# A change to a kernel

A Trainium2 kernel in raw Bass. Each change is traced through the code before it is run; then its result is given, and at the end why.

## The inputs

From the reference program:

~~~python
D_MODEL = 1024
BATCH = 1
SEQ = 2048
DEPTH = 1
N_META = 16
HEAD_DIM = 64
N_Q_HEADS = 8
N_KV_HEADS = 2
GROUP = N_Q_HEADS // N_KV_HEADS
ATTN_W = N_Q_HEADS * HEAD_DIM
KV_W = N_KV_HEADS * HEAD_DIM
CONV_W = D_MODEL - ATTN_W
IN_W = ATTN_W + 2 * KV_W + 2 * CONV_W
WINDOW = 128
BLOCK = 128
CONV_K = 31
CONV_PAD = CONV_K // 2
N_EXPERTS = 32
TOP_K = 4
D_FF = D_MODEL
SWIGLU_LIMIT = 7.0
SWIGLU_ALPHA = 1.702
RMS_EPS = 1e-6
LN_EPS = 1e-5
NEG_INF = -1e30
kernel_name = 'hymba_conformer_swa_moe_encoder_layer'
_drawn_inputs = setup_inputs
def setup_inputs(seed: int = 0) -> dict:
    key = jax.random.key(seed)
    ks = jax.random.split(key, 20)
    f = jnp.float32
    nrm = lambda k, s, sc: jax.random.normal(k, s, f) * sc
    return {
        'x': nrm(ks[0], (BATCH, SEQ, D_MODEL), 1.0),
        'meta_tokens': nrm(ks[1], (N_META, D_MODEL), 1.0),
        'norm1_g': 1.0 + nrm(ks[2], (DEPTH, D_MODEL), 0.02),
        'w_in': nrm(ks[3], (DEPTH, D_MODEL, IN_W), D_MODEL ** -0.5),
        'q_norm_g': 1.0 + nrm(ks[4], (DEPTH, HEAD_DIM), 0.02),
        'k_norm_g': 1.0 + nrm(ks[5], (DEPTH, HEAD_DIM), 0.02),
        'attn_sink': nrm(ks[6], (DEPTH, N_Q_HEADS), 0.5),
        'dw_w': nrm(ks[7], (DEPTH, CONV_K, 1, CONV_W), CONV_K ** -0.5),
        'dw_b': nrm(ks[8], (DEPTH, CONV_W), 0.02),
        'conv_ln_g': 1.0 + nrm(ks[9], (DEPTH, CONV_W), 0.02),
        'conv_ln_b': nrm(ks[10], (DEPTH, CONV_W), 0.02),
        'w_out': nrm(ks[11], (DEPTH, D_MODEL, D_MODEL), D_MODEL ** -0.5),
        'norm2_g': 1.0 + nrm(ks[12], (DEPTH, D_MODEL), 0.02),
        'router_w': nrm(ks[13], (DEPTH, D_MODEL, N_EXPERTS), D_MODEL ** -0.5),
        'router_b': nrm(ks[14], (DEPTH, N_EXPERTS), 0.01),
        'w_gate_up': nrm(ks[15], (DEPTH, N_EXPERTS, D_MODEL, 2 * D_FF), D_MODEL ** -0.5),
        'b_gate_up': nrm(ks[16], (DEPTH, N_EXPERTS, 2 * D_FF), 0.02),
        'w_down': nrm(ks[17], (DEPTH, N_EXPERTS, D_FF, D_MODEL), D_FF ** -0.5),
        'b_down': nrm(ks[18], (DEPTH, N_EXPERTS, D_MODEL), 0.02),
    }
def setup_inputs(seed=0):
    import zlib
    import numpy as np
    out = dict(_drawn_inputs(seed))
    spreads = {}
    factors = {'q_norm_g': 3.853,
     'k_norm_g': 4.099,
     'attn_sink': 137.625,
     'b_gate_up': 5.484,
     'b_down': 6.321}
    for name, (base, spread) in spreads.items():
        noise = np.random.default_rng([zlib.crc32(name.encode()), seed]).standard_normal(out[name].shape)
        drawn = base * np.exp(spread * noise) if base else spread * noise
        out[name] = __import__('jax').numpy.asarray(drawn.astype(out[name].dtype))
    for name, factor in factors.items():
        out[name] = (out[name] * factor).astype(out[name].dtype)
    return out
~~~

## The kernel

This version passes the check below. Parts that the changes do not touch are left out, as marked.

~~~python
from contextlib import ExitStack
import concourse.bass as bass
from concourse import mybir
F32 = mybir.dt.float32
F32R = mybir.dt.float32r
I32 = mybir.dt.int32
U32 = mybir.dt.uint32
ALU = mybir.AluOpType
ACT = mybir.ActivationFunctionType
AX_X = mybir.AxisListType.X
ds = bass.ds
P = 128
D = 1024
KD = D // P
SEQ = 2048
META = 16
L = META + SEQ
TILES = SEQ // P
HEAD = 64
N_Q = 8
N_KV = 2
GROUP = N_Q // N_KV
ATTN = N_Q * HEAD
KV = N_KV * HEAD
QK = ATTN + KV
CONV = D - ATTN
CC = CONV // P
IN_W = ATTN + 2 * KV + 2 * CONV
TAPS = 31
PAD = 16
BAND = 3 * P
KEYS = META + BAND
EXPERTS = 32
TOP = 4
FF = D
PASS = 384
REGION = -(-SEQ // PASS) * PASS
SLOTS = EXPERTS * REGION
ROWS = SEQ * TOP
PT = PASS // P
WIDTHS = list(range(192, PASS + 1, 32))
MAX_PASSES = (SEQ * TOP + EXPERTS * (PASS - 1)) // PASS
TABLE = 64
RMS_EPS = 1e-6
LN_EPS = 1e-5
NEG = -1e30
LIMIT = 7.0
ALPHA = 1.702
# ... lines 49 to 54 left out
    def __init__(self, eng, sem):
        self.eng, self.sem, self.base, self.n = eng, sem, 0, 0
    def begin(self, base):
        self.base, self.n = base, 0
# ... lines 59 to 80 left out
def build(nc, a, out, stop=None):
    k = Kernel()
    k.nc, k.a, k.out = nc, a, out
    k.hn = nc.dram_tensor("hn_rows", [SEQ, D], F32, kind="Internal").ap()
    k.h2 = nc.dram_tensor("h2_rows", [SEQ, D], F32, kind="Internal").ap()
    k.slot_list = nc.dram_tensor("slot_list", [SLOTS, 2], I32, kind="Internal").ap()
    k.y = [nc.dram_tensor(f"expert_rows{s}", [ROWS, D // 2], F32, kind="Internal").ap() for s in range(2)]
    k.table = nc.dram_tensor("pass_table", [TABLE, 4], I32, kind="Internal").ap()
    with ExitStack() as whole:
        k.ident = whole.enter_context(nc.sbuf_tensor("ident", [P, P], F32))
        k.eps = whole.enter_context(nc.sbuf_tensor("eps", [P, 2], F32))
        k.gates = whole.enter_context(nc.sbuf_tensor("gates", [P, TILES, TOP], F32))
        k.count = whole.enter_context(nc.sbuf_tensor("count", [P, EXPERTS], F32))
        k.tab = whole.enter_context(nc.sbuf_tensor("tab", [1, TABLE * 4], I32))
        with ExitStack() as front:
            def keep(name, shape, dt=F32):
                return front.enter_context(nc.sbuf_tensor(name, shape, dt))
            k.qT = keep("qT", [P, GROUP, SEQ])
            k.conv = keep("conv", [P, CC, L])
            with ExitStack() as mixer:
                def keep2(name, shape, dt=F32):
                    return mixer.enter_context(nc.sbuf_tensor(name, shape, dt))
# ... lines 103 to 121 left out
def project(k):
    nc, a = k.nc, k.a
    PAIR = 2 * P
    ITERS = 1 + SEQ // PAIR
    with ExitStack() as ctx:
        def sb(name, shape, dt=F32):
            return ctx.enter_context(nc.sbuf_tensor("project_" + name, shape, dt))
        def sem(name):
            return ctx.enter_context(nc.semaphore("project_" + name))
# ... lines 131 to 148 left out
        tp = ctx.enter_context(nc.psum_tensor("project_tp", [P, 2, 512], F32))
        q_ps = ctx.enter_context(nc.psum_tensor("project_q_ps", [P, ATTN], F32))
        kv_ps = ctx.enter_context(nc.psum_tensor("project_kv_ps", [P, 512], F32))
        u_ps = ctx.enter_context(nc.psum_tensor("project_u_ps", [P, CC, 2, PAIR], F32))
# ... lines 153 to 180 left out
        def rows(n, s):
            return a["meta_tokens"] if isinstance(n, int) and n == 0 else x[ds((n - 1) * PAIR + s * P, P), :]
        with nc.Block() as block:
            @block.sync
            def _(sp):
                def load(n, s, w):
                    wait(sp, xn_turned, 2 * (n - 1) + s + 1)
                    sp.dma_start(x_rows[s][0:w, :], rows(n, s)).then_inc(x_loaded[s], 16)
                for s in range(2):
                    load(0, s, META)
                for kk in range(KD):
                    sp.dma_start(w_in[:, kk, :], w_view[:, kk, :]).then_inc(w_loaded, 16)
                with sp.Fori(1, ITERS) as n:
                    for s in range(2):
                        load(n, s, P)
            @block.gpsimd
            def _(pool):
                pool.memset(k.eps[:, 0:1], RMS_EPS).then_inc(eps_ready, 1)
                pool.memset(k.eps[:, 1:2], LN_EPS).then_inc(eps_ready, 1)
                pool.memset(k.ident[:, :], 0.0).then_inc(ident_zeroed, 1)
                pool.wait_ge(ident_zeroed, 1)
                pool.affine_select(out=k.ident[:, :], in_=k.ident[:, :], compare_op=ALU.not_equal,
                                   fill=1.0, base=0, pattern=[[-1, P]], channel_multiplier=1) \
                    .then_inc(ident_ready, 1)
                pool.memset(hc[:, :, 0:PAD], 0.0).then_inc(pads_ready, 1)
                pool.memset(hc[:, :, PAD + L:], 0.0).then_inc(pads_ready, 1)
                pool.memset(k.kT[:, :], 0.0).then_inc(pads_ready, 1)
                pool.memset(k.v[:, :, :], 0.0).then_inc(pads_ready, 1)
# ... lines 209 to 406 left out
def attend(k):
    nc, a = k.nc, k.a
    with ExitStack() as ctx:
        def sb(name, shape, dt=F32):
            return ctx.enter_context(nc.sbuf_tensor("attend_" + name, shape, dt))
        def sem(name):
            return ctx.enter_context(nc.semaphore("attend_" + name))
# ... lines 414 to 431 left out
        s_ps = ctx.enter_context(nc.psum_tensor("attend_s_ps", [P, GROUP, 512], F32))
        pt_ps = ctx.enter_context(nc.psum_tensor("attend_pt_ps", [P, 2, 512], F32))
        o_ps = ctx.enter_context(nc.psum_tensor("attend_o_ps", [P, ATTN], F32))
        ot_ps = ctx.enter_context(nc.psum_tensor("attend_ot_ps", [P, ATTN], F32))
# ... lines 436 to 454 left out
        BLOCKS = TILES
        with nc.Block() as block:
            @block.sync
            def _(sp):
                sp.wait_ge(empty_made, 2)
                sp.dma_start(k.slot_list.rearrange("(p n) two -> p (n two)", p=P),
                             empty[:, :, :].rearrange("p n two -> p (n two)")).then_inc(empty_stored, 16)
                sp.wait_ge(empty_stored, 16)
            @block.gpsimd
            def _(pool):
                pool.memset(empty[:, :, 0:1], 0).then_inc(empty_made, 1)
                pool.memset(empty[:, :, 1:2], ROWS).then_inc(empty_made, 1)
                pool.memset(dist_i[:, 0:META], 0).then_inc(dist_made, 1)
                pool.iota(dist_i[:, META:], pattern=[[1, BAND]], base=-P, channel_multiplier=-1) \
                    .then_inc(dist_made, 1)
                def stage(b):
                    wait(pool, scores_ready, 2 * b)
                    pool.tensor_copy(q_block[:, :, :], k.qT[:, :, ds(b * P, P)]).then_inc(q_staged, 1)
                    pool.tensor_copy(k_band[:, :], k.kT[:, ds(b * P + META, BAND)]).then_inc(q_staged, 1)
                stage(0)
                with pool.Fori(1, BLOCKS) as b:
                    stage(b)
# ... lines 477 to 534 left out
            def _(act):
                act.dma_start(sink[:, :], a["attn_sink"][0:1, :].to_broadcast([P, N_Q])).then_inc(sink_loaded, 16)
                def exps(g, u):
                    act.wait_ge(top_ready, 2 * u + 2)
                    wait(act, probs_turned, GROUP * (u - 1))
                    for i in range(GROUP):
                        nc.scalar.activation(probs[g][:, i, :], scores[g][:, i, :], ACT.Exp,
                                             bias=neg_top[g][:, i:i + 1],
                                             accum_out=total[g][:, i:i + 1]).then_inc(probs_ready, 1)
                    nc.scalar.activation(sink_exp[g][:, :], sink_gap[g][:, :], ACT.Exp).then_inc(exp_done, 1)
                def copies(u):
                    for i in range(0, GROUP, 2):
                        h = u * GROUP + i
                        act.wait_ge(probs_turned, h + 1)
                        wait(act, pT_used, h - 1)
                        nc.scalar.activation(pT[0][:, 0:BAND], pt_ps[:, 0, 0:BAND], ACT.Copy)
                        nc.scalar.activation(pT[0][0:META, BAND:512], pt_ps[0:META, 0, BAND:512], ACT.Copy) \
                          .then_inc(pT_ready[0], 1)
                def store(b):
                    act.wait_ge(o_turned, b + 1)
                    nc.scalar.activation(k.qT[:, :, ds(b * P, P)], ot_ps[:, :].rearrange("p (i t) -> p i t", t=P),
                                         ACT.Copy).then_inc(o_stored, 1)
                act.sem_inc(o_stored, 1)
                exps(0, 0)
                exps(1, 1)
                copies(0)
                with act.Fori(1, BLOCKS) as b:
                    exps(0, 2 * b)
                    copies(2 * b - 1)
                    exps(1, 2 * b + 1)
                    copies(2 * b)
                    store(b - 1)
                copies(2 * BLOCKS - 1)
                store(BLOCKS - 1)
            @block.vector
            def _(dve):
# ... lines 571 to 627 left out
                FIRST, CHAIN = 6, 8
# ... lines 629 to 636 left out
def conv_norm(k):
    nc, a = k.nc, k.a
    SPAN = 512
    with ExitStack() as ctx:
        def sb(name, shape, dt=F32):
            return ctx.enter_context(nc.sbuf_tensor("conv_norm_" + name, shape, dt))
        def sem(name):
            return ctx.enter_context(nc.semaphore("conv_norm_" + name))
# ... lines 645 to 650 left out
        mean_ps = ctx.enter_context(nc.psum_tensor("conv_norm_mean_ps", [P, 2, SPAN], F32))
        var_ps = ctx.enter_context(nc.psum_tensor("conv_norm_var_ps", [P, 2, SPAN], F32))
# ... lines 653 to 663 left out
        def z(i, c=None):
            at = ds(META + i * SPAN, SPAN)
            return k.conv[:, :, at] if c is None else k.conv[:, c, at]
# ... lines 667 to 669 left out
            def _(pool):
                pool.memset(ones[:, :], 1.0 / CONV).then_inc(ones_ready, 1)
            @block.tensor
            def _(pe):
                pe.wait_ge(ones_ready, 1)
                def mean(i, par, m):
                    for c in range(CC):
                        mm = nc.tensor.matmul(mean_ps[:, par, :], ones[:, :], z(i, c), start=c == 0, stop=c == CC - 1)
                    mm.then_inc(mean_ready, 1)
                def variance(i, par, m):
                    pe.wait_ge(squared, i + 1)
                    for c in range(CC):
                        mm = nc.tensor.matmul(var_ps[:, par, :], ones[:, :], side[par][:, c, :],
                                              start=c == 0, stop=c == CC - 1)
                    mm.then_inc(var_ready, 1)
                for i in range(spans):
                    if i < 2:
                        mean(i, i % 2, i // 2)
                for i in range(spans):
                    variance(i, i % 2, i // 2)
                    if i + 2 < spans:
                        pe.wait_ge(centred, i + 1)
                        mean(i + 2, i % 2, i // 2)
            @block.scalar
            def _(act):
                act.dma_start(gain[:, :], a["conv_ln_g"]).then_inc(small_loaded, 16)
                act.dma_start(shift[:, :], a["conv_ln_b"]).then_inc(small_loaded, 16)
                act.wait_ge(small_loaded, 32)
                def square(i):
                    act.wait_ge(centred, i + 1)
                    wait(act, swished, i - 1)
                    nc.scalar.activation(side[i % 2][:, :, :], z(i), ACT.Square).then_inc(squared, 1)
                def sigmoid(i):
                    act.wait_ge(scaled, i + 1)
                    for c in range(CC):
                        nc.scalar.activation(side[i % 2][:, c, :], z(i, c), ACT.Sigmoid, scale=gain[:, c:c + 1],
                                             bias=shift[:, c:c + 1]).then_inc(sigmoid_ready, 1)
                def deviation(i):
                    act.wait_ge(var_ready, i + 1)
                    wait(act, scaled, i - 1)
                    nc.scalar.activation(root[i % 2][:, :], var_ps[:, i % 2, :], ACT.Sqrt, bias=k.eps[:, 1:2]) \
                      .then_inc(root_ready, 1)
                square(0)
                for i in range(spans):
                    if i + 1 < spans:
                        square(i + 1)
                    deviation(i)
                    sigmoid(i)
            @block.vector
            def _(dve):
                chain = Chain(dve, vec_chain)
                dve.wait_ge(small_loaded, 32)
                def centre(i):
                    dve.wait_ge(mean_ready, i + 1)
                    nc.vector.tensor_tensor(z(i), z(i), mean_ps[:, i % 2, :].unsqueeze(1).to_broadcast([P, CC, SPAN]),
                                            ALU.subtract).then_inc(centred, 1)
                def scale(i):
                    dve.wait_ge(root_ready, i + 1)
                    chain.after(nc.vector.reciprocal(inv[i % 2][:, :], root[i % 2][:, :]))
                    nc.vector.tensor_tensor(z(i), z(i), inv[i % 2][:, :].unsqueeze(1).to_broadcast([P, CC, SPAN]),
                                            ALU.mult).then_inc(scaled, 1)
                def swish(i):
                    dve.wait_ge(sigmoid_ready, CC * (i + 1))
                    for c in range(CC):
                        ins = nc.vector.tensor_scalar(z(i, c), z(i, c), gain[:, c:c + 1], shift[:, c:c + 1],
                                                      ALU.mult, ALU.add)
                    chain.after(ins)
                    nc.vector.tensor_tensor(z(i), z(i), side[i % 2][:, :, :], ALU.mult).then_inc(swished, 1)
                centre(0)
                for i in range(spans):
                    if i + 1 < spans:
                        centre(i + 1)
                    scale(i)
                    swish(i)
def route(k):
    nc, a = k.nc, k.a
    with ExitStack() as ctx:
        def sb(name, shape, dt=F32):
            return ctx.enter_context(nc.sbuf_tensor("route_" + name, shape, dt))
        def two(name, shape, dt=F32):
            return [sb(f"{name}{s}", shape, dt) for s in range(2)]
        def sem(name):
            return ctx.enter_context(nc.semaphore("route_" + name))
        def sem2(name):
            return [sem(f"{name}{s}") for s in range(2)]
# ... lines 755 to 759 left out
        before = sb("before", [P, P])
# ... lines 761 to 797 left out
        op_ps = ctx.enter_context(nc.psum_tensor("route_op_ps", [P, D], F32))
        tp_ps = ctx.enter_context(nc.psum_tensor("route_tp_ps", [P, KD, P], F32))
        gb_ps = ctx.enter_context(nc.psum_tensor("route_gb_ps", [P, D], F32))
        lg_ps = ctx.enter_context(nc.psum_tensor("route_lg_ps", [P, 512], F32))
        rk_ps = ctx.enter_context(nc.psum_tensor("route_rk_ps", [P, 512], F32))
# ... lines 803 to 836 left out
        with nc.Block() as block:
            @block.sync
            def _(sp):
                for g in range(N_KV):
                    sp.dma_start(w_out[g * HEAD:(g + 1) * HEAD, 0:GROUP, :], w_attn[g]).then_inc(w_loaded, 16)
                sp.dma_start(w_out[:, GROUP:, :], w_conv).then_inc(w_loaded, 16)
                def load(t, par, m):
                    wait(sp, h2_ready, t - 1)
                    sp.dma_start(x_t[par][:, :], x[ds(t * P, P), :]).then_inc(x_loaded[par], 16)
                def store_hn(t, par, m):
                    sp.wait_ge(hn_ready, t + 1)
                    sp.dma_start(k.hn[ds(t * P, P), :], hn[par][:, :]).then_inc(hn_stored[par], 16)
                def store_h2(t, par, m):
                    sp.wait_ge(h2b_ready, t + 1)
                    sp.dma_start(k.h2[ds(t * P, P), :], h2b[par][:, :]).then_inc(h2b_stored[par], 16)
                def nothing(t, par, m):
                    pass
                pipeline(sp, TILES, [load, store_hn, nothing, store_h2])
                for s in range(2):
                    sp.wait_ge(hn_stored[s], 16 * (TILES // 2))
                    sp.wait_ge(h2b_stored[s], 16 * (TILES // 2))
            @block.gpsimd
            def _(pool):
                pool.memset(ones[:, :], 1.0).then_inc(made, 1)
                pool.iota(col_i[:, :], pattern=[[1, EXPERTS]], base=0, channel_multiplier=0).then_inc(made, 1)
                pool.iota(token_i[:, :], pattern=[[0, 1]], base=0, channel_multiplier=1).then_inc(made, 1)
                pool.iota(choice_i[:, :], pattern=[[1, TOP]], base=0, channel_multiplier=0).then_inc(made, 1)
                pool.wait_ge(made, 4)
                pool.affine_select(out=before[:, :], in_=ones[:, :], compare_op=ALU.is_gt, fill=0.0, base=0,
                                   pattern=[[1, P]], channel_multiplier=-1).then_inc(made_masks, 1)
                def stage(t, par, m):
                    wait(pool, proj_ready, t - 1)
                    pool.tensor_copy(mixed[par][:, 0:GROUP, :], k.qT[:, :, ds(t * P, P)]).then_inc(staged, 1)
                    pool.tensor_copy(mixed[par][:, GROUP:, :], k.conv[:, :, ds(t * P + META, P)]).then_inc(staged, 1)
                def nothing(t, par, m):
                    pass
                def scatter(t, par, m):
                    pool.wait_ge(placed, t + 1)
                    pool.sem_inc(scatter_begun, 1)
                    for j in range(TOP):
                        pool.indirect_dma_start(
                            k.slot_list, bass.IndirectOffsetOnAxis(ap=place_i[par][:, j:j + 1], axis=0),
                            tile_entry[par][:, j, :], None).then_inc(scattered[par], 16)
                pipeline(pool, TILES, [stage, nothing, scatter])
                for s in range(2):
                    pool.wait_ge(scattered[s], 16 * TOP * (TILES // 2))
            @block.scalar
            def _(act):
                act.dma_start(rw[:, :, :], a["router_w"][0].rearrange("(k p) e -> p k e", p=P)).then_inc(small_loaded, 16)
                act.dma_start(rb[:, :], a["router_b"][0:1, :].to_broadcast([P, EXPERTS])).then_inc(small_loaded, 16)
                act.dma_start(g2[:, :], a["norm2_g"][0:1, :].to_broadcast([P, D])).then_inc(small_loaded, 16)
                act.dma_start(b_down[:, :], a["b_down"][0]).then_inc(small_loaded, 16)
                def square(t, par, m):
                    act.wait_ge(h2_ready, t + 1)
                    wait(act, ss_ready, t)
                    nc.scalar.activation(squares[:, :], h2[par][:, :], ACT.Square, accum_out=ss[par][:, :]) \
                      .then_inc(ss_ready, 1)
                    act.wait_ge(ss_ready, t + 1)
                    nc.scalar.activation(root[par][:, :], ss[par][:, :], ACT.Sqrt, scale=1.0 / D,
                                         bias=k.eps[:, 0:1]).then_inc(root_ready, 1)
                def router(t, par, m):
                    act.wait_ge(hn_turned, t + 1)
                    wait(act, router_ready, t)
                    nc.scalar.activation(hnT[:, :, :], tp_ps[:, :, :], ACT.Copy).then_inc(hnT_ready, 1)
                    act.wait_ge(best_ready, t + 1)
                    nc.scalar.activation(powers[par][:, :], best[par][:, 0:TOP], ACT.Exp, bias=neg_best[:, 0:1],
                                         accum_out=power_sum[par][:, :]).then_inc(powers_ready, 1)
                def gate_up(t, par, m):
                    act.wait_ge(rank_ready, t + 1)
                    wait(act, bias_ready, t)
                    nc.scalar.activation(gateT[:, :], lg_ps[0:EXPERTS, P:2 * P], ACT.Copy).then_inc(gateT_ready, 1)
                pipeline(act, TILES, [square, router, gate_up])
# ... lines 909 to 951 left out
            def _(dve):
                setup = Chain(dve, vec_setup)
                norm, choose, put = Chain(dve, chain0), Chain(dve, chain1), Chain(dve, chain2)
                CHOOSE, PUT = 7, 6
# ... lines 956 to 1027 left out
def plan(k):
    nc = k.nc
    with ExitStack() as ctx:
        def sb(name, shape, dt=F32):
            return ctx.enter_context(nc.sbuf_tensor("plan_" + name, shape, dt))
        def sem(name):
            return ctx.enter_context(nc.semaphore("plan_" + name))
        T = TABLE
# ... lines 1036 to 1056 left out
            def _(pool):
                pool.iota(row_i[:, :], pattern=[[0, 1]], base=0, channel_multiplier=1).then_inc(rows_made, 1)
                pool.memset(ones[:, :], 1.0).then_inc(rows_made, 1)
                pool.iota(col_i[:, :], pattern=[[1, EXPERTS]], base=0, channel_multiplier=0).then_inc(rows_made, 1)
            @block.vector
            def _(dve):
                chain = Chain(dve, vec_chain)
                count = k.count[0:T, :]
                dve.wait_ge(rows_made, 3)
                chain.after(nc.vector.tensor_copy(row[:, :], row_i[:, :]))
                chain.after(nc.vector.tensor_copy(col[:, :], col_i[:, :]))
                chain.after(nc.vector.tensor_scalar(passes[:, :], count, 0.0, None, ALU.is_gt))
                for j in range(1, -(-REGION // PASS)):
                    chain.after(nc.vector.scalar_tensor_tensor(out=passes[:, :], in0=count, scalar=float(j * PASS),
                                                               in1=passes[:, :], op0=ALU.is_gt, op1=ALU.add))
                chain.after(nc.vector.tensor_tensor_scan(upto[:, :], ones[:, :], passes[:, :], 0.0,
                                                         ALU.mult, ALU.add))
                chain.after(nc.vector.tensor_scalar(past[:, :], upto[:, :], row[:, 0:1], None, ALU.is_le))
                chain.after(nc.vector.tensor_reduce(expert[:, :], past[:, :], AX_X, ALU.add))
                chain.after(nc.vector.tensor_tensor(past_passes[:, :], past[:, :], passes[:, :], ALU.mult))
                chain.after(nc.vector.tensor_reduce(used[:, :], past_passes[:, :], AX_X, ALU.add))
                chain.after(nc.vector.tensor_scalar(entry[:, 0:1], expert[:, :], float(EXPERTS - 1), None, ALU.min))
                chain.after(nc.vector.tensor_tensor(chunk[:, :], row[:, :], used[:, :], ALU.subtract))
                chain.after(nc.vector.tensor_scalar(chunk[:, :], chunk[:, :], float(PASS), None, ALU.mult))
                chain.after(nc.vector.scalar_tensor_tensor(out=entry[:, 1:2], in0=entry[:, 0:1],
                                                           scalar=float(REGION), in1=chunk[:, :],
                                                           op0=ALU.mult, op1=ALU.add))
                chain.after(nc.vector.tensor_scalar(entry[:, 1:2], entry[:, 1:2], float(SLOTS - PASS), None, ALU.min))
                chain.after(nc.vector.tensor_copy(entry[:, 2:3], upto[:, EXPERTS - 1:EXPERTS]))
                chain.after(nc.vector.tensor_scalar(past[:, :], col[:, :], entry[:, 0:1], None, ALU.is_equal))
                chain.after(nc.vector.tensor_tensor(past[:, :], past[:, :], count, ALU.mult))
                chain.after(nc.vector.tensor_reduce(expert[:, :], past[:, :], AX_X, ALU.add))
                chain.after(nc.vector.tensor_tensor(entry[:, 3:4], expert[:, :], chunk[:, :], ALU.subtract))
                chain.after(nc.vector.tensor_scalar(entry[:, 3:4], entry[:, 3:4], 0.0, None, ALU.max))
                nc.vector.tensor_copy(entry_i[:, :], entry[:, :]).then_inc(table_ready, 1)
            @block.sync
            def _(sp):
                sp.wait_ge(table_ready, 1)
                sp.dma_start(k.table, entry_i[:, :]).then_inc(table_stored, 16)
                sp.wait_ge(table_stored, 16)
                sp.dma_start(k.tab[:, :], k.table.rearrange("r c -> (r c)").rearrange("(one n) -> one n", one=1)) \
                  .then_inc(table_loaded, 16)
                sp.wait_ge(table_loaded, 16)
def pass_count(k, eng):
    return eng.value_load(k.tab[0:1, 2:3], min_val=1, max_val=MAX_PASSES)
def pass_expert(k, eng, p):
    return eng.value_load(k.tab[0:1, ds(p * 4, 1)], min_val=0, max_val=EXPERTS - 1)
def pass_rows(k, eng, p):
    return eng.value_load(k.tab[0:1, ds(p * 4 + 3, 1)], min_val=0, max_val=SEQ)
def pass_slot(k, eng, p):
    return eng.value_load(k.tab[0:1, ds(p * 4 + 1, 1)], min_val=0, max_val=SLOTS - PASS)
def experts(k):
    nc, a = k.nc, k.a
    CHUNKS = 6
    BUFFERS = 3
    LEAD = 2
    HALF = 512
    F = FF // P
    with ExitStack() as ctx:
        def sb(name, shape, dt=F32):
            return ctx.enter_context(nc.sbuf_tensor("experts_" + name, shape, dt))
        def two(name, shape, dt=F32):
            return [sb(f"{name}{s}", shape, dt) for s in range(2)]
        def sem(name):
            return ctx.enter_context(nc.semaphore("experts_" + name))
        def sem2(name):
            return [sem(f"{name}{s}") for s in range(2)]
        raw = [sb(f"raw{s}", [P, KD // 2, HALF]) for s in range(3)]
        wh = [sb(f"wh{s}", [P, KD, HALF], F32R) for s in range(3)]
        wl = [sb(f"wl{s}", [P, KD, HALF], F32R) for s in range(3)]
        xs = sb("xs", [P, PT, D])
        xh = sb("xh", [P, KD, PASS], F32R)
        xl = sb("xl", [P, KD, PASS], F32R)
        ah = sb("ah", [P, F, PASS], F32R)
        al = sb("al", [P, F, PASS], F32R)
        index = sb("index", [P, PT, 2], I32)
        to_row = sb("to_row", [P, PT], I32)
        g_act = two("g_act", [P, PASS])
        u_act = two("u_act", [P, PASS])
        sg = two("sg", [P, PASS])
        gs = two("gs", [P, PASS])
        act_f = two("act_f", [P, PASS])
        y_rows = two("y_rows", [P, HALF])
        bias_rows = sb("bias_rows", [EXPERTS, 2 * FF // 4])
        bias_gu = sb("bias_gu", [P, 2 * F, EXPERTS])
        gu_ps = ctx.enter_context(nc.psum_tensor("experts_gu_ps", [P, 2, 2, 512], F32))
        dn_ps = ctx.enter_context(nc.psum_tensor("experts_dn_ps", [P, 2, 512], F32))
        xt_ps = ctx.enter_context(nc.psum_tensor("experts_xt_ps", [P, 2, 512], F32))
        bias_loaded = sem("bias_loaded")
        bias_turned = sem("bias_turned")
        bias_copied = sem("bias_copied")
        w_loaded = [sem(f"w_loaded{s}") for s in range(3)]
        high_ready = sem("high_ready")
        low_ready = sem("low_ready")
        index_loaded = sem("index_loaded")
        gather_begun = sem("gather_begun")
        gathered = sem("gathered")
        rows_kept = sem("rows_kept")
        x_turned = sem("x_turned")
        xh_ready = sem("xh_ready")
        xl_ready = sem("xl_ready")
        banks_cleared = sem("banks_cleared")
        gu_ready = sem("gu_ready")
        g_ready = sem("g_ready")
        gu_taken = sem("gu_taken")
        sg_ready = sem("sg_ready")
        gs_ready = sem("gs_ready")
        act_ready = sem("act_ready")
        ah_ready = sem("ah_ready")
        al_ready = sem("al_ready")
        dn_ready = sem("dn_ready")
        y_ready = sem("y_ready")
        y_stored = sem2("y_stored")
        y_free = sem("y_free")
        w_gu = a["w_gate_up"][0].rearrange("e (k p) f -> e p k f", p=P)
        w_dn = a["w_down"][0].rearrange("e (k p) f -> e p k f", p=P)
        with nc.Block() as block:
            @block.sync
            def _(sp):
                BQ = 2 * FF // 4
                for q in range(4):
                    wait(sp, bias_turned, q)
                    sp.dma_start(bias_rows[:, :], a["b_gate_up"][0, :, q * BQ:(q + 1) * BQ]) \
                      .then_inc(bias_loaded, 16)
                def load(e, c, part, j):
                    sp.wait_ge(low_ready, j + 1)
                    to = (2 * c + part) % 3
                    ks = slice(part * 4, part * 4 + 4)
                    if c < 4:
                        for side in range(2):
                            first = side * FF + c * 256
                            sp.dma_start(raw[to][:, :, side * 256:(side + 1) * 256],
                                         w_gu[ds(e, 1), :, ks, first:first + 256]
                                         .rearrange("one p k f -> p (one k) f")).then_inc(w_loaded[to], 16)
                    else:
                        for side in range(2):
                            k0 = part * 4 + side * 2
                            sp.dma_start(raw[to][:, side * 2:side * 2 + 2, :],
                                         w_dn[ds(e, 1), :, k0:k0 + 2, (c - 4) * HALF:(c - 3) * HALF]
                                         .rearrange("one p k f -> p (one k) f")).then_inc(w_loaded[to], 16)
                total = pass_count(k, sp)
                first = pass_expert(k, sp, 0)
                for c in range(LEAD):
                    for part in range(2):
                        load(first, c, part, 2 * c + part)
                with sp.Fori(0, total) as p:
                    e = pass_expert(k, sp, p)
                    for c in range(LEAD, CHUNKS):
                        for part in range(2):
                            load(e, c, part, p * (2 * CHUNKS) + (2 * c + part))
                    e_next = pass_expert(k, sp, p + 1)
                    for c in range(LEAD):
                        for part in range(2):
                            load(e_next, c, part, p * (2 * CHUNKS) + (2 * (CHUNKS + c) + part))
            @block.gpsimd
            def _(pool):
                def gather(p, n):
                    slot = pass_slot(k, pool, p)
                    pool.dma_start(index[:, :, :], k.slot_list[ds(slot, PASS), :].rearrange("(t p) two -> p t two", p=P)) \
                        .then_inc(index_loaded, 16)
                    pool.wait_ge(index_loaded, 16 * n)
                    pool.sem_inc(gather_begun, 1)
                    for t in range(PT):
                        pool.indirect_dma_start(xs[:, t, :], None, k.hn,
                                                bass.IndirectOffsetOnAxis(ap=index[:, t, 0:1], axis=0)) \
                            .then_inc(gathered, 16)
                def keep_rows(n):
                    pool.sem_inc(gather_begun, 1)
                    pool.tensor_copy(to_row[:, :], index[:, :, 1]).then_inc(rows_kept, 1)
                    pool.wait_ge(rows_kept, n)
                    pool.sem_inc(gather_begun, 1)
                total = pass_count(k, pool)
                gather(0, 1)
                pool.wait_ge(x_turned, 2 * PT)
                keep_rows(1)
                gather(1, 2)
                with pool.Fori(0, total) as p:
                    for f in range(F):
                        pool.wait_ge(sg_ready, p * F + (f + 1))
                        pool.tensor_tensor(gs[f % 2][:, :], g_act[f % 2][:, :], sg[f % 2][:, :], ALU.mult).then_inc(gs_ready, 1)
                    for q in range(2 * PT):
                        half, t = q // PT, q % PT
                        pool.wait_ge(y_ready, p * (2 * PT) + (q + 3))
                        pool.sem_inc(gather_begun, 1)
                        pool.indirect_dma_start(k.y[half], bass.IndirectOffsetOnAxis(ap=to_row[:, t:t + 1], axis=0),
                                                y_rows[q % 2][:, :], None, bounds_check=ROWS - 1, oob_is_err=False) \
                            .then_inc(y_stored[q % 2], 16)
                        pool.wait_ge(y_stored[q % 2], (p * PT + (q // 2 + 1)) * 16)
                        pool.sem_inc(y_free, 1)
                    pool.wait_ge(x_turned, p * (2 * PT) + 4 * PT)
                    keep_rows(p + 2)
                    gather(p + 2, p + 3)
                pool.wait_ge(gathered, (total + 2) * (16 * PT))
            @block.scalar
            def _(act):
                def high(p, c, part):
                    if c >= BUFFERS:
                        act.wait_ge(gu_ready, p * F + 2 * (c - BUFFERS + 1))
                    elif not isinstance(p, int) and c == 0:
                        act.wait_ge(gu_ready, (p - 1) * F + F)
                    elif not isinstance(p, int) and c == 1:
                        act.wait_ge(dn_ready, (p - 1) * (2 * PT) + PT)
                    of = (2 * c + part) % 3
                    act.wait_ge(w_loaded[of], (p * (2 * CHUNKS // 3) + ((2 * c + part) // 3 + 1)) * 32)
                    nc.scalar.activation(wh[c % 3][:, part * 4:part * 4 + 4, :], raw[of][:, :, :], ACT.Copy) \
                      .then_inc(high_ready, 1)
                def x_high(p, q):
                    act.wait_ge(x_turned, p * (2 * PT) + (q + 1))
                    k0, t = q % 2 * 4, q // 2
                    nc.scalar.activation(xh[:, k0:k0 + 4, t * P:(t + 1) * P],
                                         xt_ps[:, q % 2, :].rearrange("p (k t) -> p k t", t=P), ACT.Copy) \
                      .then_inc(xh_ready, 1)
                act.sem_inc(y_ready, 2)
                act.sem_inc(y_free, 2)
                total = pass_count(k, act)
                for c in range(LEAD):
                    for part in range(2):
                        high(0, c, part)
                for q in range(2 * PT):
                    x_high(0, q)
                with act.Fori(0, total) as p:
                    def act_high(f):
                        act.wait_ge(act_ready, p * F + (f + 1))
                        nc.scalar.activation(ah[:, f, :], act_f[f % 2][:, :], ACT.Copy).then_inc(ah_ready, 1)
                    for f in range(F):
                        act.wait_ge(g_ready, p * F + (f + 1))
                        nc.scalar.activation(sg[f % 2][:, :], g_act[f % 2][:, :], ACT.Sigmoid, scale=ALPHA) \
                          .then_inc(sg_ready, 1)
                        if f >= 1:
                            act_high(f - 1)
                        if f < F - 2:
                            high(p, LEAD + f // 2, f % 2)
                    act_high(F - 1)
                    high(p, CHUNKS - 1, 0)
                    x_high(p + 1, 0)
                    for q in range(2 * PT):
                        if q + 1 < 2 * PT:
                            x_high(p + 1, q + 1)
                        act.wait_ge(dn_ready, p * (2 * PT) + (q + 1))
                        act.wait_ge(y_free, p * (2 * PT) + (q + 1))
                        nc.scalar.activation(y_rows[q % 2][:, :], dn_ps[:, q % 2, :], ACT.Copy).then_inc(y_ready, 1)
                        if q == 0:
                            high(p, CHUNKS - 1, 1)
                        elif q <= 2 * LEAD:
                            high(p + 1, (q - 1) // 2, (q - 1) % 2)
            @block.tensor
            def _(pe):
                total = pass_count(k, pe)
                for q in range(4):
                    pe.wait_ge(bias_loaded, 16 * (q + 1))
                    wait(pe, bias_copied, q)
                    for i in range(4):
                        mm = nc.tensor.transpose(xt_ps[:, 0, i * EXPERTS:(i + 1) * EXPERTS],
                                                 bias_rows[:, i * P:(i + 1) * P], k.ident[0:EXPERTS, 0:EXPERTS])
                    mm.then_inc(bias_turned, 1)
                pe.wait_ge(bias_copied, 4)
                def turn(p, q):
                    k0, t = q % 2 * 4, q // 2
                    pe.wait_ge(gathered, (p + 1) * (16 * PT))
                    pe.wait_ge(xl_ready, p * (2 * PT) + (q + 1))
                    for i in range(4):
                        mm = nc.tensor.transpose(xt_ps[:, q % 2, i * P:(i + 1) * P],
                                                 xs[:, t, (k0 + i) * P:(k0 + i + 1) * P], k.ident[:, :])
                    mm.then_inc(x_turned, 1)
                for q in range(2 * PT):
                    turn(0, q)
                def gate_up(p, width):
                    for c in range(4):
                        h, lo = wh[c % 3], wl[c % 3]
                        pe.wait_ge(low_ready, p * (2 * CHUNKS) + (2 * c + 2 + 3))
                        for f2 in range(2):
                            f = 2 * c + f2
                            pe.wait_ge(gu_taken, p * F + (f + 1))
                            for part in range(2):
                                at = slice(part * 256 + f2 * P, part * 256 + (f2 + 1) * P)
                                o = gu_ps[:, f2, part, 0:width]
                                for kk in range(KD):
                                    nc.tensor.matmul(o, h[:, kk, at], xh[:, kk, 0:width], start=kk == 0, stop=False)
                                    nc.tensor.matmul(o, h[:, kk, at], xl[:, kk, 0:width], start=False, stop=False)
                                    mm = nc.tensor.matmul(o, lo[:, kk, at], xh[:, kk, 0:width], start=False,
                                                          stop=kk == KD - 1)
                            mm.then_inc(gu_ready, 1)
                def by_width(p, rows, widths):
                    if len(widths) == 1:
                        gate_up(p, widths[0])
                        return
                    mid = len(widths) // 2
                    with pe.If(rows > widths[mid - 1]):
                        by_width(p, rows, widths[mid:])
                    with pe.Else():
                        by_width(p, rows, widths[:mid])
                def down(p, q, wait_rows):
                    half, t = q // PT, q % PT
                    h, lo = wh[(4 + half) % 3], wl[(4 + half) % 3]
                    o = dn_ps[:, q % 2, :]
                    for f in range(F):
                        if wait_rows:
                            pe.wait_ge(al_ready, p * F + (f + 1))
                        at = slice(t * P, (t + 1) * P)
                        nc.tensor.matmul(o, ah[:, f, at], h[:, f, :], start=f == 0, stop=False)
                        nc.tensor.matmul(o, ah[:, f, at], lo[:, f, :], start=False, stop=False)
                        mm = nc.tensor.matmul(o, al[:, f, at], h[:, f, :], start=False, stop=f == F - 1)
                    mm.then_inc(dn_ready, 1)
                pe.wait_ge(banks_cleared, 2)
                with pe.Fori(0, total) as p:
                    rows = pass_rows(k, pe, p)
                    pe.wait_ge(xl_ready, p * (2 * PT) + (2 * PT + 2))
                    by_width(p, rows, WIDTHS)
                    turn(p + 1, 0)
                    for q in range(2 * PT):
                        half, t = q // PT, q % PT
                        if q + 1 < 2 * PT:
                            turn(p + 1, q + 1)
                        if t == 0:
                            pe.wait_ge(low_ready, p * (2 * CHUNKS) + (2 * (4 + half) + 2 + 3))
                        pe.wait_ge(y_ready, p * (2 * PT) + (q + 1))
                        if t == 0:
                            down(p, q, q == 0)
                        else:
                            with pe.If(rows > t * P):
                                down(p, q, False)
                            with pe.Else():
                                pe.wait_ge(dn_ready, p * (2 * PT) + q)
                                pe.sem_inc(dn_ready, 1)
            @block.vector
            def _(dve):
                def low(p, c, part):
                    dve.wait_ge(high_ready, p * (2 * CHUNKS) + (2 * c + part + 1))
                    ks = slice(part * 4, part * 4 + 4)
                    nc.vector.tensor_tensor(wl[c % 3][:, ks, :], raw[(2 * c + part) % 3][:, :, :],
                                            wh[c % 3][:, ks, :].bitcast(F32), ALU.subtract) \
                      .then_inc(low_ready, 1)
                def x_low(p, q):
                    dve.wait_ge(xh_ready, p * (2 * PT) + (q + 1))
                    k0, t = q % 2 * 4, q // 2
                    at = slice(t * P, (t + 1) * P)
                    nc.vector.tensor_tensor(xl[:, k0:k0 + 4, at],
                                            xt_ps[:, q % 2, :].rearrange("p (k t) -> p k t", t=P),
                                            xh[:, k0:k0 + 4, at].bitcast(F32), ALU.subtract).then_inc(xl_ready, 1)
                dve.sem_inc(low_ready, 3)
                dve.sem_inc(xl_ready, 2)
                dve.sem_inc(gu_taken, 2)
                total = pass_count(k, dve)
                for q in range(4):
                    dve.wait_ge(bias_turned, q + 1)
                    nc.vector.tensor_scalar(bias_gu[:, 4 * q:4 * q + 4, :],
                                            xt_ps[:, 0, 0:4 * EXPERTS].rearrange("p (c e) -> p c e", e=EXPERTS),
                                            1.0 if q >= 2 else 0.0, None, ALU.add).then_inc(bias_copied, 1)
                dve.wait_ge(bias_copied, 4)
                nc.vector.memset(gu_ps[:, :, :, :], 0.0).then_inc(banks_cleared, 1)
                nc.vector.memset(dn_ps[:, :, :], 0.0).then_inc(banks_cleared, 1)
                for c in range(LEAD):
                    for part in range(2):
                        low(0, c, part)
                for q in range(2 * PT):
                    x_low(0, q)
                with dve.Fori(0, total) as p:
                    e = pass_expert(k, dve, p)
                    def take(f):
                        dve.wait_ge(gu_ready, p * F + (f + 1))
                        nc.vector.tensor_scalar(g_act[f % 2][:, :], gu_ps[:, f % 2, 0, 0:PASS],
                                                bias_gu[:, f, ds(e, 1)], LIMIT, ALU.add, ALU.min) \
                          .then_inc(g_ready, 1)
                        nc.vector.tensor_scalar(u_act[f % 2][:, :], gu_ps[:, f % 2, 1, 0:PASS],
                                                bias_gu[:, F + f, ds(e, 1)], LIMIT + 1.0, ALU.add, ALU.min) \
                          .then_inc(gu_taken, 1)
                    def act_mul(f):
                        dve.wait_ge(gu_taken, p * F + (f + 3))
                        dve.wait_ge(gs_ready, p * F + (f + 1))
                        nc.vector.scalar_tensor_tensor(out=act_f[f % 2][:, :], in0=u_act[f % 2][:, :],
                                                       scalar=1.0 - LIMIT, in1=gs[f % 2][:, :],
                                                       op0=ALU.max, op1=ALU.mult).then_inc(act_ready, 1)
                    def act_low(f):
                        dve.wait_ge(ah_ready, p * F + (f + 1))
                        nc.vector.tensor_tensor(al[:, f, :], act_f[f % 2][:, :], ah[:, f, :].bitcast(F32),
                                                ALU.subtract).then_inc(al_ready, 1)
                    for f in range(F):
                        take(f)
                        if f >= 1:
                            act_mul(f - 1)
                            act_low(f - 1)
                        if f < F - 2:
                            low(p, LEAD + f // 2, f % 2)
                    act_mul(F - 1)
                    act_low(F - 1)
                    low(p, CHUNKS - 1, 0)
                    x_low(p + 1, 0)
                    for q in range(2 * PT):
                        if q + 1 < 2 * PT:
                            x_low(p + 1, q + 1)
                        if q == 0:
                            low(p, CHUNKS - 1, 1)
                        elif q <= 2 * LEAD:
                            low(p + 1, (q - 1) // 2, (q - 1) % 2)
def combine(k):
    nc = k.nc
    out = k.out[0]
    with ExitStack() as ctx:
        def two(name, shape, dt=F32):
            return [ctx.enter_context(nc.sbuf_tensor(f"combine_{name}{s}", shape, dt)) for s in range(2)]
        def sem(name):
            return ctx.enter_context(nc.semaphore("combine_" + name))
        def sem2(name):
            return [sem(f"{name}{s}") for s in range(2)]
        HALF = D // 2
        h2 = two("h2", [P, D])
        rows = two("rows", [P, 2, TOP, HALF])
        h2_loaded = sem2("h2_loaded")
        rows_loaded = sem2("rows_loaded")
        summed = sem("summed")
        out_stored = sem2("out_stored")
        vec_chain = sem("vec_chain")
        def nothing(t, par, m):
            pass
        with nc.Block() as block:
            @block.sync
            def _(sp):
                def load(t, par, m):
                    wait(sp, summed, 2 * (t - 1))
                    for half in range(2):
                        sp.dma_start(rows[par][:, half, :, :].rearrange("p j c -> p (j c)"),
                                     k.y[half][ds(t * (P * TOP), P * TOP), :].rearrange("(p j) c -> p (j c)", j=TOP)) \
                          .then_inc(rows_loaded[par], 16)
                pipeline(sp, TILES, [load, nothing])
            @block.scalar
            def _(act):
                def load(t, par, m):
                    wait(act, out_stored[par], 16 * m)
                    act.dma_start(h2[par][:, :], k.h2[ds(t * P, P), :]).then_inc(h2_loaded[par], 16)
                def store(t, par, m):
                    act.wait_ge(summed, 2 * t + 2)
                    act.dma_start(out[ds(t * P, P), :], h2[par][:, :]).then_inc(out_stored[par], 16)
                pipeline(act, TILES, [load, store])
                for s in range(2):
                    act.wait_ge(out_stored[s], 16 * (TILES // 2))
            @block.vector
            def _(dve):
                chain = Chain(dve, vec_chain)
                def add(t, par, m):
                    chain.begin(t * (TOP - 1))
                    dve.wait_ge(h2_loaded[par], 16 * (m + 1))
                    dve.wait_ge(rows_loaded[par], 32 * (m + 1))
                    for j in range(TOP):
                        for half in range(2):
                            cols = slice(half * HALF, (half + 1) * HALF)
                            ins = nc.vector.scalar_tensor_tensor(
                                out=h2[par][:, cols], in0=rows[par][:, half, j, :],
                                scalar=k.gates[:, ds(t, 1), j:j + 1].rearrange("p one j -> p (one j)"),
                                in1=h2[par][:, cols], op0=ALU.mult, op1=ALU.add)
                            if j == TOP - 1:
                                ins.then_inc(summed, 1)
                        if j < TOP - 1:
                            chain.after(ins)
                pipeline(dve, TILES, [add, nothing])
NAMES = ["x", "meta_tokens", "norm1_g", "w_in", "q_norm_g", "k_norm_g", "attn_sink", "dw_w", "dw_b", "conv_ln_g",
         "conv_ln_b", "w_out", "norm2_g", "router_w", "router_b", "w_gate_up", "b_gate_up", "w_down", "b_down"]
def lay_out(inputs):
    import numpy as np
    arrays = {name: np.asarray(inputs[name]) for name in NAMES}
    for name in ("norm1_g", "dw_b", "conv_ln_g", "conv_ln_b"):
        arrays[name] = arrays[name][0].reshape(-1, P).T
    for name in ("q_norm_g", "k_norm_g"):
        arrays[name] = arrays[name][0].reshape(HEAD, 1)
    arrays["dw_w"] = arrays["dw_w"][0, :, 0, :].T
    return {"in_" + name: np.ascontiguousarray(v) for name, v in arrays.items()}
def kernel(**inputs):
    import concourse.bacc as bacc
    from concourse.bass_utils import run_bass_kernel_spmd
    nc = bacc.Bacc("TRN2", target_bir_lowering=False, num_devices=1)
    arrays = lay_out(inputs)
    aps = {name[3:]: nc.dram_tensor(name, a.shape, mybir.dt.from_np(a.dtype), kind="ExternalInput").ap()
           for name, a in arrays.items()}
    out = nc.dram_tensor("out", (1, SEQ, D), F32, kind="ExternalOutput").ap()
    build(nc, aps, out)
    result = run_bass_kernel_spmd(nc, [arrays], core_ids=[0])
    return result.results[0]["out"]
~~~

## The check

Each version is built for the chip and then run in the instruction-level simulator with its race detector on. The run must end, and the outputs must be finite and agree with the reference within bounds. A version can fail by a data race, a semaphore race, a deadlock, NaN or inf, wrong values, a read of memory that it has not written, or a refusal by the build. The simulator fills memory that was never written with NaN and refuses most reads of bytes that still belong to an earlier tile.

## Change 1, to the kernel above

~~~diff
--- before.py
+++ after.py
@@ -1284,21 +1284,20 @@
                           .then_inc(sg_ready, 1)
                         if f >= 1:
                             act_high(f - 1)
-                        if f < F - 2:
+                        if f < F - 1:
                             high(p, LEAD + f // 2, f % 2)
                     act_high(F - 1)
-                    high(p, CHUNKS - 1, 0)
                     x_high(p + 1, 0)
+                    x_high(p + 1, 1)
+                    high(p, CHUNKS - 1, 1)
                     for q in range(2 * PT):
-                        if q + 1 < 2 * PT:
-                            x_high(p + 1, q + 1)
                         act.wait_ge(dn_ready, p * (2 * PT) + (q + 1))
                         act.wait_ge(y_free, p * (2 * PT) + (q + 1))
                         nc.scalar.activation(y_rows[q % 2][:, :], dn_ps[:, q % 2, :], ACT.Copy).then_inc(y_ready, 1)
-                        if q == 0:
-                            high(p, CHUNKS - 1, 1)
-                        elif q <= 2 * LEAD:
-                            high(p + 1, (q - 1) // 2, (q - 1) % 2)
+                        if q + 2 < 2 * PT:
+                            x_high(p + 1, q + 2)
+                        if q < 2 * LEAD:
+                            high(p + 1, q // 2, q % 2)
             @block.tensor
             def _(pe):
                 total = pass_count(k, pe)
@@ -1434,20 +1433,20 @@
                         take(f)
                         if f >= 1:
                             act_mul(f - 1)
+                            if f < F - 1:
+                                low(p, LEAD + (f - 1) // 2, (f - 1) % 2)
                             act_low(f - 1)
-                        if f < F - 2:
-                            low(p, LEAD + f // 2, f % 2)
                     act_mul(F - 1)
                     act_low(F - 1)
+                    x_low(p + 1, 0)
+                    x_low(p + 1, 1)
                     low(p, CHUNKS - 1, 0)
-                    x_low(p + 1, 0)
+                    low(p, CHUNKS - 1, 1)
                     for q in range(2 * PT):
-                        if q + 1 < 2 * PT:
-                            x_low(p + 1, q + 1)
-                        if q == 0:
-                            low(p, CHUNKS - 1, 1)
-                        elif q <= 2 * LEAD:
-                            low(p + 1, (q - 1) // 2, (q - 1) % 2)
+                        if q + 2 < 2 * PT:
+                            x_low(p + 1, q + 2)
+                        if q < 2 * LEAD:
+                            low(p + 1, q // 2, q % 2)
 def combine(k):
     nc = k.nc
     out = k.out[0]
~~~

### Trace

1. The hunks, in order.
 - Activation stream, in the `f` loop: `f < F - 2` becomes `f < F - 1`, so trip 6 issues `high(p, 5, 0)` (raw[1], wh[2]). The later `high(p, CHUNKS - 1, 0)` goes.
 - Activation stream, before the `q` loop: `x_high(p+1,0)`, `x_high(p+1,1)`, then `high(p,5,1)` (raw[2], wh[2]). Both banks of xt_ps are touched.
 - Activation stream, in the `q` loop: `x_high(p+1,q+2)` for q<4 and `high(p+1,q//2,q%2)` for q<4, both after the y_rows copy.
 - Vector stream: `low` moves between `act_mul(f-1)` and `act_low(f-1)`, for f=1..6. `x_low` 0 and 1 come next, then `low(p,5,0)` and `low(p,5,1)`. The `q` loop issues `x_low(q+2)` and `low(p+1,q//2,q%2)` for q<4.
 - No shape, tensor or semaphore is added.

2. Are the counted orders of `high` and `low` still complete? Number the parts j=2c+part. The activation stream does j=4..10 at f=0..6, then 11, then 12..15 at q=0..3. The vector stream does 4..9 at f=1..6, then 10, 11, then 12..15. With the prelude's 0..3 both run consecutively, 12 per pass, so `p * (2 * CHUNKS) + (2 * c + part + 1)` names the right increment. x_high and x_low run 0,1,2,..5, six per pass. The counts hold.

3. Can raw be overwritten early, or a load never be issued? `sp.wait_ge(low_ready, j + 1)` with `dve.sem_inc(low_ready, 3)` lets load j start after low j-3.
 - high 4 (f=0) needs low 1, and high 6 (f=2) needs low 3; both are earlier work.
 - high 7 (f=3) needs low 4, which is issued in vector trip 1. high 8 needs low 5 (trip 2), high 9 needs low 6 (trip 3), high 10 at f=6 needs low 7 (trip 4), and high 11 needs low 8 (trip 5).
 - high 12 (q=0) needs low 9 (trip 6). high 13 (q=1) needs low 10 and high 14 (q=2) low 11, both before the vector q loop. high 15 (q=3) needs low 12, at vector q=0.
 Each low itself follows its high through high_ready, so both readers of a raw slot precede the next load. The w_loaded wait `((2 * c + part) // 3 + 1) * 32` still sees one load per slot at a time.

4. Does the f loop make a cycle?
 - Vector trip f does take(f), act_mul(f-1), low 3+f, act_low(f-1). Low 3+f needs activation trip f-1's high, which lies behind sigmoid f-1 (take f-1) and act_high(f-2) (act_mul f-2). All of these were issued in earlier vector trips.
 - act_low(f-1) waits `ah_ready`, from activation trip f, behind g_ready for f and act_ready for f-1. Both are already issued.
 - At f=7, activation trip 6 may hold on high 10 before sigmoid 7. High 10 needs gu_ready p*8+6, load 10 and low 7, all behind vector trip 4 or the tensor engine's chunk 2. No edge comes back from trip 7.
 - gate_up c=2 needs low 5 (13-pass counting: 2*2+2+3=9, low count 6), given at vector trip 2, before take(4). c=3 needs low 7 (11, count 8), given at trip 4, before take(6). Without the delay the lows came a trip sooner; the new position is still ahead of every take that depends on it.

   Correction: "13-pass counting" is no quantity in the code; the 9 is simply the wait value with the three initial increments included.

5. Does high(5,0), now earlier, clobber weights? It writes wh[2], last read by chunk 2. `act.wait_ge(gu_ready, p * F + 2 * (c - BUFFERS + 1))` gives 6, the last matmul of f=5, which reads wh[2] and wl[2]. The Trainium skill states matmuls start and complete in program order, so the earlier ones are done as well. low(5,*) writes wl[2] only after high_ready, so it inherits this order.

6. Do the next pass's heads clobber weights, being issued one trip earlier?
 - high(p+1,0,*) at q=0,1 writes wh[0], last read by chunk 3; its wait becomes gu_ready p*8+8.
 - high(p+1,1,*) at q=2,3 writes wh[1], read by down q=0..2; its wait becomes dn_ready p*6+3.
 - high(p+1,2,*) has no branch at c=2. wh[2] is read by down q=3..5. The activation stream still executes `act.wait_ge(dn_ready, p * (2 * PT) + (q + 1))` at q=5 before the next pass's f=0, and `high(p,2,0)` follows in that stream. This one rests on stream order, and the closing wait survives.

7. Do the x turns deadlock or collide in xt_ps? turn(p+1,q) waits `xl_ready` (p+1)*6+q+1 with 2 granted, hence x_low q-2.
 - x_high 0 follows turn 0, after by_width. x_high 1 follows turn 1, which precedes down(0) in the tensor stream and needs no new x_low. So the activation stream need not copy any y first.
 - high 11 does not depend on down. The vector stream's x_low 0, 1 then low 10, 11 all complete.
 - turn 2 (tensor q=1) needs x_low 0; x_high 2 comes at activation q=0 after dn 1. Down(0) needs low 9 (wait 13) and al_ready 8, both before x_low 0 in the vector stream.
 - turn 3 (q=2) needs x_low 1, and down(2) needs y 0, copied at activation q=0 before x_high 2.
 - turn 4 (q=3) needs x_low 2 at vector q=0; its x_high 2 is at activation q=0. Then low 11 (wait 15) and y 1.
 - turn 5 (q=4) needs x_low 3, behind low 12, whose high 12 is at activation q=0; x_high 3 is at q=1.
 - Down 4 and 5 wait only for y 2 and y 3. x_high 5 at activation q=3 waits on turn 5, which needs nothing later than activation q=1.
 The chain has no cycle. For skipped rows the else branch waits dn_ready p*6+q, then increments; the count is unchanged.

8. Do the two readers of one bank meet? x_low(q) follows x_high(q) by xh_ready; x_high(q+2) follows turn q+2, which follows x_low(q). x_high 1 beside x_low 0 uses the other bank. The PSUM collision rule of the Trainium skill (different engines, same bank and quadrant) is therefore kept by semaphores.

9. xh and xl against gate_up(p): x_turned for turn(p+1,0) comes after by_width in the tensor stream, whose matmuls complete in order. The next gate_up waits (p+1)*6+8, that is all six x_lows.

10. Small buffers after the reorder.
 - act_low(f-1) reads act_f after ah_ready, itself after act_ready, so the read-after-write on the vector engine has a semaphore path even with low between.
 - act_mul(f) overwrites act_f[f%2] after act_low(f-2), which waited for act_high(f-2).
 - g_act[f%2] and sg are guarded by act_mul(f-2)'s gs_ready wait, still before take(f).
 - y_rows keeps y_free, and dn_ps keeps y_ready.
 - ah and al of the next pass follow dn_ready p*6+6, still waited at q=5.

11. The last trip: p=total-1 issues high and low 12..15 and x for p+1, matched by loads with e_next and the gather made one pass ahead. The gather for p+2 waits x_turned p*6+12, met by turn(p+1,5). The prelude is unaltered, so trip 0 finds j=0..3 and six x_lows done. Some helpers (`wait`, `Chain`) are left out in part, but no moved line depends on `Chain`.

12. Weighing: no hazard or cycle was found. The riskiest moved access is high(p+1,1,0) at q=2, writing wh[1] as soon as half 0 is finished; `act.wait_ge(dn_ready, (p - 1) * (2 * PT) + PT)` closes it. The arithmetic and operands are unchanged. The forecast is a pass.

Verdict before the run: it passes the check (chance of passing: 94 in 100).

### Result

The version passed the check.

## Why change 1 passed

A near version failed with a data race:

~~~text
RaceCondition: Single-core race (core 0)
READ(experts_raw1) without proper synchronization with prior op WRITE(experts_raw1) that updates experts_w_loaded1 to 144, but this READ only waited on experts_w_loaded1 >= 128. The prior op is SDMA packets on HWDGE queue of SP (qSPDynamicHW) engines 0,1,2,3,4,5,6,7,8,9,10,11,12,13,14,15 (#110 on engine 0).
[cut]
~~~

From that version to this one:

~~~diff
--- before.py
+++ after.py
@@ -1434,5 +1434,6 @@
                         if f >= 1:
                             act_mul(f - 1)
-                            low(p, LEAD + (f - 1) // 2, (f - 1) % 2)
+                            if f < F - 1:
+                                low(p, LEAD + (f - 1) // 2, (f - 1) % 2)
                             act_low(f - 1)
                     act_mul(F - 1)
~~~

The rule is in the code: `sp.wait_ge(low_ready, j + 1)` counts increments without naming parts, so each part must be subtracted once. With `dve.sem_inc(low_ready, 3)`, load 13 starts at 14, which is three plus parts 0 to 10. It refills raw[1], whose last reader must then be `low(p, CHUNKS - 1, 0)`, part 10.

The inner `if f < F - 1:` keeps that true. Trips 1 to 6 issue parts 4 to 9; parts 10 and 11 follow once each, and 12 to 15 come in the q loop, twelve per pass.

Without that test, trip 7 computes c = 2 + 6 // 2 = 5, part 0, so part 10 runs there and again after `x_low(p + 1, 1)`. The first run raises low_ready to 14 and releases load 13 while the second still has to read raw[1].

The message fits pass 0: part 10 waits `(10 // 3 + 1) * 32` = 128, and the first of load 13's two transfers makes 144. The message does not print the reading instruction; the second `low(p, CHUNKS - 1, 0)` is the likely one, ordered behind 128 through high_ready. In the kernel before the change, `if f < F - 2:` with a single later call kept part 10 single.

On a chip. No chip run of this version is shown, and a pass in the simulator leaves that open.

The trace in hindsight. The forecast was right. Step 2 decided it: parts 4 to 9 in trips 1 to 6, then 10 and 11, "12 per pass". Step 3 carried that into the raw slots. Every step recounts as true; the slip "13-pass counting" in step 4 is corrected in place. Step 12 names a wh[1] write as the riskiest access, while the near version broke on the low_ready count that step 2 had closed. The pass settles for the simulator the schedule doubts of steps 4 and 7 (no cycle). Step 11 mentions left-out helpers but rests nothing on them.

To carry over. When calls that increment a counted semaphore are moved between a loop and its tail, list the index each trip produces, including the last, and check that every part is issued exactly once, because one repeat releases the next refill of a shared buffer early.
